# A change to a kernel

A Trainium2 kernel in Tile. Each change is traced through the code before it is run; then its result is given, and at the end why.

## The inputs

From the reference program:

~~~python
D_MODEL = 1024
BATCH = 1
SEQ = 128
DEPTH = 1
DEC_BATCH = 1
DEC_SEQ = 1024
PAST_LEN = 128
GRID_W = 64
MLA_HEADS = 8
Q_LORA = 384
KV_LORA = 256
QK_NOPE = 64
QK_ROPE = 32
V_DIM = 64
QK_SCALE = (QK_NOPE + QK_ROPE) ** -0.5
QBLK = 128
ROPE_BASE = 10000.0
HG_HEADS = 8
HG_DK = 64
HG_DV = 64
CHUNK = 16
D_FF = 2816
EPS = 1e-6
N_MOD = 9
MLA_W = MLA_HEADS * V_DIM
HG_KW = HG_HEADS * HG_DK
HG_W = HG_HEADS * HG_DV
IN_SPLITS = (Q_LORA, KV_LORA, QK_ROPE, HG_KW, HG_KW, HG_KW, HG_W, HG_W, D_MODEL, D_MODEL)
D_IN = Q_LORA + KV_LORA + QK_ROPE + 3 * HG_KW + 2 * HG_W + 2 * D_MODEL
kernel_name = "hybrid_mla_hgrn2_prefix_dit_step"
_drawn_inputs = setup_inputs
def setup_inputs(seed: int = 0) -> dict:
    key = jax.random.key(seed)
    ks = list(jax.random.split(key, 32))
    D = D_MODEL
    def nrm(shape, s=1.0):
        return s * jax.random.normal(ks.pop(), shape, jnp.float32)
    def gain(shape):
        return 1.0 + nrm(shape, 0.1)
    return {
        "x_prompt": nrm((BATCH, SEQ, D)),
        "x_sample": nrm((DEC_BATCH, DEC_SEQ, D)),
        "cache_ckv": nrm((DEC_BATCH, DEPTH, PAST_LEN, KV_LORA)),
        "cache_krope": nrm((DEC_BATCH, DEPTH, PAST_LEN, QK_ROPE)),
        "state_hgrn": nrm((DEC_BATCH, DEPTH, 2, HG_HEADS, HG_DK, HG_DV), 0.5),
        "c": nrm((DEC_BATCH, D)),
        "c_ctx": nrm((D,)),
        "w_ada": nrm((DEPTH, D, N_MOD * D), 0.5 * D ** -0.5),
        "b_ada": nrm((DEPTH, N_MOD * D), 0.01),
        "norm_g": gain((DEPTH, 3, D)),
        "ffn1_w1": nrm((DEPTH, D, D_FF), D ** -0.5),
        "ffn1_w3": nrm((DEPTH, D, D_FF), D ** -0.5),
        "ffn1_w2": nrm((DEPTH, D_FF, D), D_FF ** -0.5),
        "ffn2_w1": nrm((DEPTH, D, D_FF), D ** -0.5),
        "ffn2_w3": nrm((DEPTH, D, D_FF), D ** -0.5),
        "ffn2_w2": nrm((DEPTH, D_FF, D), D_FF ** -0.5),
        "w_in": nrm((DEPTH, D, D_IN), D ** -0.5),
        "q_norm_g": gain((DEPTH, Q_LORA)),
        "w_qb": nrm((DEPTH, Q_LORA, MLA_HEADS * (QK_NOPE + QK_ROPE)), Q_LORA ** -0.5),
        "kv_norm_g": gain((DEPTH, KV_LORA)),
        "w_kvb": nrm((DEPTH, KV_LORA, MLA_HEADS * (QK_NOPE + V_DIM)), KV_LORA ** -0.5),
        "w_up_attn": nrm((DEPTH, MLA_W, D), MLA_W ** -0.5),
        "hg_gamma": nrm((2, DEPTH + 1, HG_KW), 0.5),
        "hg_norm_g": gain((DEPTH, HG_DV)),
        "w_up_rec": nrm((DEPTH, HG_W, D), HG_W ** -0.5),
        "w_out": nrm((DEPTH, D, D), D ** -0.5),
        "final_g": gain((D,)),
    }
def setup_inputs(seed=0):
    import zlib
    import numpy as np
    out = dict(_drawn_inputs(seed))
    spreads = {}
    factors = {'cache_ckv': 8.0,
     'cache_krope': 8.0,
     'state_hgrn': 8.0,
     'b_ada': 2.716,
     'q_norm_g': 8.0,
     'w_qb': 2.747,
     'hg_norm_g': 5.551}
    for name, (base, spread) in spreads.items():
        noise = np.random.default_rng([zlib.crc32(name.encode()), seed]).standard_normal(out[name].shape)
        drawn = base * np.exp(spread * noise) if base else spread * noise
        out[name] = __import__('jax').numpy.asarray(drawn.astype(out[name].dtype))
    for name, factor in factors.items():
        out[name] = (out[name] * factor).astype(out[name].dtype)
    return out
~~~

## The kernel

This version passes the check below. Parts that the changes do not touch are left out, as marked.

~~~python
from contextlib import ExitStack
from functools import partial
from itertools import chain, islice
import concourse.bass as bass
import concourse.tile as tile
from concourse import mybir
from concourse.bass import ts
F32 = mybir.dt.float32
F32R = mybir.dt.float32r
BF16 = mybir.dt.bfloat16
U8 = mybir.dt.uint8
AF = mybir.ActivationFunctionType
ALU = mybir.AluOpType
AX = mybir.AxisListType
PSUM = bass.MemoryType.PSUM
DRAM = bass.MemoryType.DRAM
P = 128
D = 1024
# ... lines 19 to 21 left out
T = TL + TC
TW = T + 8
CW = 384
NCH = T // CW
FF = 2816
NF = FF // P
ORDER = (2, 0, 1)
FINAL = (768, 1152), (0, 512), (512, 768)
G = 32
H = 8
# ... lines 32 to 35 left out
QW = T // 4
QUARTERS = [(q * QW, (q + 1) * QW) for q in range(4)]
QS = 3, 0, 1, 2
QORDER = [QUARTERS[q] for q in QS]
# ... lines 40 to 42 left out
GROUPS = (3, 2), (7, 3), (13, 3)
# ... lines 44 to 72 left out
class Trunk:
    def __init__(self, tc, a, o):
        self.tc, self.nc, self.a, self.o = tc, tc.nc, a, o
    def run(self):
        self.part, self.mode, self.chunks, self.bg = {}, "ffn1", ORDER, iter(())
# ... lines 78 to 98 left out
    def start(self):
        nc, a, pp, fp = self.nc, self.a, self.pp, self.fp
# ... lines 101 to 127 left out
        def sums(k):
            ps = pp.tile([P, P], F32, tag="ps1", bufs=1, name="adap")
# ... lines 130 to 146 left out
        def vectors(k, row):
            ps = pp.tile([P, 2, 2], F32, tag="ps1", bufs=1, name="adat")
# ... lines 149 to 153 left out
            hi, lo = [t[:, k % 4, QW : QW + 2] for t in self.B[QS[0]][k // 4]]
# ... lines 155 to 163 left out
        def unit(j, q, k):
            (wh, wl), (xh, xl), n = ws[j], self.B[q][k // 4], cols[q]
            term = wh[:, k], wl[:, k], xh[:, k % 4, :n], xl[:, k % 4, :n]
            self.mm3(ps[j, q], [term], start=k == 0, stop=k == KT - 1, pin=pin)
        def spin(n):
            p = pp.tile([P, P], F32, tag="ps1", bufs=1, name="warm")
# ... lines 170 to 172 left out
        def stat(c):
            p = pp.tile([P, CW], F32, tag="ps1", bufs=1, name="nps")
# ... lines 175 to 190 left out
        def gate(q):
            t = self.gated[q] = self.slim("sl")
            pin(nc.vector.tensor_mul(t, ps[0, q][:, :QW], self.rs[:, slice(*QUARTERS[q])]))
# ... lines 194 to 198 left out
        ps = {u: self.bank(t, "ps", cols[u[1]]) for u, t in zip(units, homes)}
        spin(8)
        row = sums(0)
        vectors(0, row)
        spin(5)
        for k in range(KT):
            last = k == KT - 1
# ... lines 206 to 210 left out
            sq = [square(k, c, CW) for c in ORDER] if last else [square(k, v, 2 * QW) for v in range(2)]
            if k and not last:
# ... lines 213 to 217 left out
            for n, (j, q) in enumerate(order):
# ... lines 219 to 221 left out
                if not last and n == (4 if k == 0 else 1):
# ... lines 223 to 225 left out
                if last and 2 < n < 6:
# ... lines 227 to 241 left out
        self.pre = ws, (w1, self.hl(next_raw(1), [P, KT, P], nc.vector, pin))
# ... lines 243 to 284 left out
    def ffn_pools(self, st):
# ... lines 286 to 288 left out
        self.fp = st.enter_context(tc.tile_pool(name="fp", bufs=1, reuse_waits="tile"))
        self.pp = st.enter_context(tc.tile_pool(name="pp", bufs=1, space=PSUM, reuse_waits="tile"))
    def hl(self, raw, shape, eng=None, pin=lambda i: i, home=None):
        if home == "half":
            wh, wl = [[self.half(n, F32R)[:, : D // 2] for _ in range(2)] for n in ("wxh", "wxl")]
            for v in range(2):
                src = raw[:, 0, ts(v, D // 2)]
                self.nc.scalar.copy(wh[v], src)
                self.nc.gpsimd.tensor_sub(wl[v], src, wh[v])
            return wh, wl
        if home in ("pieces", "own"):
# ... lines 300 to 303 left out
            for v in range(2):
                k = slice(4 * v, 4 * v + 4)
# ... lines 306 to 324 left out
    def load_w(self, src, kt, m, pin=lambda i: i, home=None, eng=None):
        raw = self.wp.tile([P, kt, m], F32, tag="raw", bufs=2, name="raw")
        pin(self.nc.sync.dma_start(raw, src))
# ... lines 328 to 393 left out
    def rstd(self, r, ps, w=CW, out=None, pin=lambda i: i):
# ... lines 395 to 400 left out
        pin(nc.scalar.activation(r, ps, AF.Ln, bias=self.epst))
# ... lines 402 to 405 left out
    def stat(self, c, k):
        nc = self.nc
        lo, hi = span(c)
        cs, n = slice(lo, hi), hi - lo
# ... lines 410 to 418 left out
    def norm(self, c, i):
        nc = self.nc
        lo, hi = span(c)
        cs = slice(lo, hi)
# ... lines 423 to 425 left out
        last, tail = self.mode == "mix", i == 2 and c == QORDER[-1]
        if last:
# ... lines 428 to 432 left out
        for k in range(KT):
# ... lines 434 to 437 left out
            if last:
# ... lines 439 to 452 left out
            if i == 2:
                q, r, j = self.place(c)
                nc.sync.dma_start(self.hd[r, k % 4][:, 2 * (k // 4) + j], t)
                th, tl = [v[:, k % 4] for v in self.B[q][k // 4]]
# ... lines 457 to 465 left out
    def stat_end(self, c, out=None):
# ... lines 467 to 469 left out
        ps = self.pp.tile([P, hi - lo], F32, tag=self.st[0], bufs=self.st[1], name="nps")
# ... lines 471 to 477 left out
    def split(self, q, k, pin):
        nc = self.nc
        for lo, hi, s in segs(QUARTERS[q]):
            g = self.gs[:, 0, k, s : s + 1]
            xv = self.x[k][:, lo:hi]
            hv, lv = [t[:, k % 4, lo - q * QW : hi - q * QW] for t in self.B[q][k // 4]]
            pin(nc.scalar.activation(hv, xv, AF.Identity, scale=g))
            pin(nc.vector.scalar_tensor_tensor(lv, xv, g, hv, ALU.mult, ALU.subtract))
    def mm3(self, ps, terms, start=True, stop=True, pin=lambda i: i):
# ... lines 487 to 493 left out
    def dense(self, w, c, tag, bufs, m=P):
# ... lines 495 to 500 left out
    def dense_g(self, w, c, tag, bufs, m=P):
        wh, wl = w
        ps = self.pp.tile([m, CW], F32, tag=tag, bufs=bufs, name=tag)
        cs = slice(c * CW, (c + 1) * CW)
# ... lines 505 to 509 left out
    def down(self, ws, hs, gm, c, m, tag="dn", bufs=3):
        nc = self.nc
        lo, hi = span(c)
        cs = slice(lo, hi)
        ps = self.pp.tile([P, hi - lo], F32, tag=tag, bufs=bufs, name=tag)
# ... lines 515 to 532 left out
    def down_last(self, w2, fs, hs, gm, nxt, early={}):
# ... lines 534 to 547 left out
        tail = iter(())
        for c in self.chunks:
            cs = slice(*span(c))
# ... lines 551 to 560 left out
    def down_final(self, ws, hs, gm):
        nc, pin = self.nc, self.tc.keep_in_program_order
        self.lnexp()
        fin = iter(())
        for lo, hi in FINAL:
            n, first, last = hi - lo, (lo, hi) == FINAL[0], (lo, hi) == FINAL[-1]
            steps = (0, 0, 1, 0, 1, 2, 2, 0) if last else (0, 0, 1, 1, 2, 2, 2, 2)
# ... lines 568 to 572 left out
            if first:
                for m in range(3):
                    early[m] = self.pp.tile([P, n], F32, tag="dn", bufs=3, name="dn")
                    self.mm3(early[m], terms(m)[:3], stop=False, pin=pin)
            for m in range(KT):
# ... lines 578 to 580 left out
                else:
                    ps = self.pp.tile([P, n], F32, tag="dn", bufs=3, name="dn")
                    self.mm3(ps, terms(m)[:2], stop=False, pin=pin)
                    if last and m == 2:
# ... lines 585 to 594 left out
                if last and m > 3:
                    pend.append(sq)
                    if m == 4:
                        stat = self.pp.tile([P, n], F32, tag="up", bufs=3, name="nps")
# ... lines 599 to 603 left out
                if not (last and m == 2):
                    for _ in range(steps[m]):
                        next(fin, None)
            if last:
# ... lines 608 to 618 left out
    def final(self, lo, hi, pin, ps=None):
        nc, n = self.nc, hi - lo
        r = self.rs[:, lo:hi]
        if ps is None:
            ps = self.pp.tile([P, n], F32, tag="st", bufs=1, name="nps")
            pin(nc.tensor.matmul(ps, self.ones, r, start=True, stop=True))
        pin(nc.scalar.activation(r, ps, AF.Ln, bias=self.epst))
# ... lines 626 to 651 left out
    def mixer(self):
# ... lines 653 to 659 left out
        with ExitStack() as st:
            self.fp = st.enter_context(tc.tile_pool(name="hp", bufs=1, reuse_waits="tile"))
            self.pp = st.enter_context(tc.tile_pool(name="pp", bufs=1, space=PSUM, reuse_waits="tile"))
            self.st, self.nt, self.hfb = ("sm", 3), ("t", 3), 2
            self.hgrn()
        with ExitStack() as st:
            self.kp = self.fp = st.enter_context(tc.tile_pool(name="kp", bufs=1, reuse_waits="tile"))
            self.pp = st.enter_context(tc.tile_pool(name="pp", bufs=1, space=PSUM, reuse_waits="tile"))
# ... lines 668 to 670 left out
    def proj_g(self, w, c, tag="mm"):
        return self.dense_g(w, c, tag, 3 if tag == "lv" else self.mmb)
# ... lines 673 to 676 left out
    def proj_f(self, i, h, out):
# ... lines 678 to 681 left out
        for c in ORDER:
# ... lines 683 to 687 left out
            for r, o in ((slice(0, 64), 0), (slice(64, P), 1)):
# ... lines 689 to 693 left out
    def proj_q(self, i, out):
        q = out["q"] = self.tt(F32, "q")
        w = self.load_w(self.a["w_in"][i], KT, P, home="pieces" if i == 2 else "low")
        for c in ORDER:
            ps = yield from self.proj_g(w, c, "lv" if i == 2 and c != ORDER[2] else "mm")
# ... lines 699 to 703 left out
    def proj_v(self, i, out):
# ... lines 705 to 707 left out
        for c in ORDER:
            ps = yield from self.proj_g(w, c, "lv" if i == 3 and c != ORDER[0] else "mm")
# ... lines 710 to 713 left out
    def turn_v(self, out, c, t):
        pt = self.pp.tile([P, CW], F32, tag="sm", bufs=3, name="vt")
# ... lines 716 to 724 left out
    def group(self, *steps):
        for s in steps:
            if s is not None:
                next(s, None)
        later, self.later, self.soon = self.later, self.soon, []
        for f in later:
            f()
    def norm_gate(self, pair):
        nc = self.nc
        oT = pair["o"]
        assert pair["no"] == 4
        sq = self.tt(F32, "osq")[:, :T]
        nc.scalar.activation(sq, oT[:, :T], AF.Square)
        held = pair["held"] = []
        def norm():
# ... lines 740 to 742 left out
            pair["normed"] = 1
# ... lines 744 to 746 left out
    def beside(self, work, pair):
        for _ in work:
            yield
            if pair["no"] == 4 and "held" not in pair:
                self.norm_gate(pair)
    def proj_gate(self, i, p, pair):
        nc = self.nc
        if "held" not in pair:
            self.norm_gate(pair)
        oT, held = pair["o"], pair["held"]
# ... lines 757 to 767 left out
        for c in ORDER:
# ... lines 769 to 772 left out
            f = partial(put, slice(c * CW, (c + 1) * CW), s)
            if "normed" in pair:
                f()
            else:
                held.append(f)
            yield
    def proj_sg(self, j):
        w = self.load_w(self.a["w_in"][20 + j], KT, P, home="low")
        for c in ORDER:
            s = self.sigm((yield from self.proj_g(w, c)))
            self.nc.sync.dma_start(self.sg[j // KT, j % KT][:, c * CW : (c + 1) * CW], s)
            yield
    def hgrn(self):
        nc, pin = self.nc, self.tc.keep_in_program_order
        self.mmb = 2
        for tag, n in (("lv", 3), ("mm", 2), ("sm", 3)):
            self.pp.tile([P, 512], F32, tag=tag, bufs=n, name=tag)
        f32 = lambda n, sh: self.fp.tile(sh, F32, name=n)
        A, B = slice(0, 64), slice(64, P)
        self.kr = {m: f32(f"kr{m}", [P, CW]) for m in (8, 16, 32, 64)}
        self.XY = [f32(n, [P, 48, 8]) for n in "XY"]
        self.A1 = [f32(f"A1_{i}", [P, 3, G]) for i in range(2)]
        self.A2 = f32("A2", [P, 3, G])
        self.cnt, self.later, self.soon, self.due, self.sigs = 0, [], [], [], []
        heads = [{} for _ in range(H)]
        pairs = [{} for _ in range(4)]
        sgs = [self.proj_sg(j) for j in range(2 * KT)]
        def feed(h):
            p = h // 2
            r = [self.proj_f(5 * p + h % 2, h, heads[h])]
            if h % 2 == 0:
                r += [self.proj_q(5 * p + 2, pairs[p]), self.proj_v(5 * p + 3, pairs[p])]
            return r
        def scan_of(h):
            p = h // 2
            if h % 2 == 0:
                pairs[p]["o"] = self.tt(F32, "oT")
            d = heads[h]
            d["pair"] = pairs[p]
            d["h"], d["QP"], d["As"] = h, self.tt(F32, "QP"), {}
            d["Gall"] = self.fp.tile([P, 9], F32, tag="Gall", bufs=2, name="Gall")
            return d
        def work_of(h):
            p = h // 2
            work = feed(h + 1) if h + 1 < H else []
            if h and h % 2 == 0:
                work = work + [sgs.pop(), self.beside(sgs.pop(), pairs[p - 1])]
                work += [self.proj_gate(5 * p - 1, p - 1, pairs[p - 1])]
            if not h:
                work.append(fill)
            while len(work) < 4 - (h == 3) + (h == H - 1):
                work.append(sgs.pop())
            return chain(*work)
        pre = iter(())
        f, q, v = feed(0)
        def root_hook():
            next(v)
            next(self.tail)
        self.root_hook = root_hook
        for _ in range(2):
            next(f)
        next(v)
        fill = sgs.pop()
        for t in [*self.kr.values(), *self.A1, self.A2]:
            pin(nc.gpsimd.memset(t, 0.0))
        def rest():
            for g in (q, v, f, q, fill, fill, v, f, q):
                for _ in range(2):
                    yield next(g)
        for i, _ in enumerate(rest()):
            if i < 8:
                next(self.tail)
            if i == 11:
                assert next(self.tail, 1)
                for t in self.XY:
                    pin(nc.vector.memset(t[:, :, 3:4], 1.0))
                d = scan_of(0)
                pre = self.scan_pre(d, ORDER[0])
            next(pre, None)
        for _ in pre:
# ... lines 853 to 862 stand in the diff
                h1, n1 = divmod(p + 1, NCH)
                while min(heads[h1].get("nf", 0), pairs[h1 // 2].get("nq", 0)) <= n1:
                    next(work)
                if n1 == 0:
                    last, d = d, scan_of(h1)
                pre = self.scan_pre(d, ORDER[n1])
            def slots(k):
                for _ in range(k):
# ... lines 871 to 889 stand in the diff
            if i % 2 == 0 and todo:
                self.split_up(todo.pop(0))
        for p in todo:
            self.split_up(p)
        for n, _ in enumerate(self.proj_gate(19, 3, pairs[3])):
            self.tick()
            if n == 0:
                self.group()
        while self.due:
            self.tick()
    def split_up(self, p):
        nc = self.nc
        raw = self.wp.tile([P, KT, P], F32, tag="raw", bufs=2, name="raw")
        for i in range(2):
            nc.sync.dma_start(raw[:, 4 * i : 4 * i + 4], self.a["w_up"][2 * p + i][:, 4:8])
        for i, w in enumerate(self.hl(raw, [P, KT, P], home="low")):
            nc.sync.dma_start(self.wrec[p, i], w.rearrange("p k m -> p (k m)").bitcast(F32))
    def load_up(self, p):
        r = []
        for i, tag in enumerate(("wh", "wl")):
            w = self.wp.tile([P, KT, P], F32R, tag=tag, bufs=3, name=tag)
            self.nc.sync.dma_start(w.rearrange("p k m -> p (k m)").bitcast(F32), self.wrec[p, i])
            r.append(w)
        return r
    def tmp(self, n, bufs=1, sh=(P, CW)):
        return self.fp.tile(list(sh), F32, tag=n, bufs=bufs, name=n)
    def scan_pre(self, d, b):
        nc = self.nc
        fs, q, QP, hh = d["f"], d["pair"]["q"], d["QP"], d["h"] % 2
        A, B = slice(0, 64), slice(64, P)
        c0 = b * CW
        X, Y = self.XY
        tmp = self.tmp
        fv = fs[:, c0 : c0 + CW].rearrange("p (n e) -> p n e", e=8)
        kk = tmp("kk")
        nc.scalar.activation(kk[A], fs[A, c0 : c0 + CW], AF.Copy, scale=-1.0, bias=1.0)
        nc.scalar.activation(kk[B], fs[B, c0 + 1 : c0 + CW + 1], AF.Copy, scale=-1.0, bias=1.0)
        qx = tmp("qx")
        for r in (A, B):
            nc.scalar.copy(qx[r], q[64 * hh : 64 * hh + 64, c0 : c0 + CW])
        yield
        for out, pos, off, eng in ((X, (2, 1, 0), 1, nc.vector), (Y, (4, 5, 6, 7), 0, nc.gpsimd)):
            for n, o in enumerate(pos):
                ov, iv = out[:, :, o : o + 1], fv[:, :, o + off : o + off + 1]
                if n == 0:
                    nc.scalar.copy(ov, iv)
                else:
                    eng.tensor_mul(ov, iv, out[:, :, pos[n - 1] : pos[n - 1] + 1])
        nc.vector.reciprocal(Y[:, :, 0:3], X[:, :, 0:3])
        yield
        nc.vector.reciprocal(X[:, :, 4:8], Y[:, :, 4:8])
        yield
        Kb, Qb, KE = tmp("Kb", 2), tmp("Qb", 2), tmp("KE", 3)
        flat = lambda t: t.rearrange("p n e -> p (n e)")
        for r, x, y in ((A, X, Y), (B, Y, X)):
            nc.vector.tensor_mul(Kb[r], kk[r], flat(x)[r])
            nc.vector.tensor_mul(Qb[r], qx[r], flat(y)[r])
        yield
        TK, TQ, Tm = tmp("TK", 3, (P, 48)), tmp("TQ", 3, (P, 48)), tmp("T8", 3, (P, 48))
        f8 = fs[:, c0 + 8 : c0 + 8 + CW - 7 : 8]
        nc.vector.tensor_copy(TK[A], Y[A, :, 7])
        nc.vector.tensor_copy(TK[B], X[B, :, 0])
        nc.vector.tensor_mul(TQ[A], X[A, :, 0], fv[A, :, 0])
        nc.vector.tensor_mul(TQ[B], Y[B, :, 7], f8[B])
        nc.vector.tensor_mul(Tm, TK, TQ)
        e8 = lambda t: t.rearrange("p (n e) -> p n e", e=8)
        bc = lambda t, m: t.unsqueeze(2).to_broadcast([t.shape[0], t.shape[1], m])
# ... lines 957 to 964 stand in the diff
        A, B = slice(0, 64), slice(64, P)
        c0 = b * CW
        tmp = self.tmp
        if b == ORDER[0]:
            d["dS"] = self.fp.tile([P, 9, 64], F32, tag="dS", bufs=2, name="dS")
            S = d["S"] = self.fp.tile([P, 8, 64], F32, tag="S", bufs=2, name="S")
            nc.sync.dma_start(S[A, 0], self.a["state"][d["h"], 0])
            nc.sync.dma_start(S[B, 7], self.a["state"][d["h"], 1])
        dS = d["dS"]
        A1, A2 = self.A1[self.cnt % 2], self.A2
        self.cnt += 1
        Kb, Qb, KE, Tm = d["pre"]
        Af = d["As"][b] = tmp("Af", 6, (P, 3, P))
        bc = lambda t, m: t.unsqueeze(2).to_broadcast([t.shape[0], t.shape[1], m])
        qp = QP[:, c0 : c0 + CW]
        lv = lambda: self.pp.tile([P, 3, 64], F32, tag="lv", bufs=3, name="lv")
        mb = lambda i: self.mask[:, i].unsqueeze(1).to_broadcast([P, 3, G])
        def products(parts, k, q, blocks):
            for j in range(3):
                kj, qj = k[:, ts(j, P)], q[:, ts(j, P)]
                for ki, qi in blocks:
                    for r, ps in parts:
                        n = qi.stop - qi.start
# ... lines 988 to 1006 stand in the diff
                blocks = [c for k, q in blocks for c in ((k, q), (q, k))]
            products([(slice(0, P), ps)], self.kr[m], qp, blocks)
            if m >= G:
                for k, q in blocks:
                    nc.scalar.copy(Af[k, :, q], ps[k, :, :m])
            tv = Tm.rearrange("p (n h) -> p n h", h=2)
            tL, tR = tv[:, :, 0], tv[:, :, 1]
            Tn = Gall[:, 3 * b : 3 * b + 3] if m == 64 else tmp(f"T{2 * m}", 3, (P, CW // (2 * m)))
            for r, eng, t, side, tt in (
                (A, nc.vector, KE, 0, tR),
                (B, nc.vector, KE, 1, tL),
                (A, nc.gpsimd, qp, 1, tL),
                (B, nc.vector, qp, 0, tR),
            ):
                v = hm(t, m)[r, :, side]
# ... lines 1022 to 1028 stand in the diff
                Ad = tmp("Ad", 2, (P, 3, G))
                nc.vector.tensor_add(Ad, A1, A2)
                for u, _ in diag:
                    nc.scalar.copy(Af[u, :, u], Ad[u])
            Tm = Tn
            yield
        pt = self.pp.tile([P, 3, P], F32, tag="sm", bufs=3, name="kt")
        for j in range(3):
            nc.tensor.transpose(pt[:, j], KE[:, ts(j, P)], self.ident)
        kT = tmp("kT", 2, (P, 3, P))
        nc.scalar.copy(kT, pt)
        yield
        V = d["pair"]["V"]
        assert d["pair"]["nv"] > ORDER.index(b)
        pd = self.pp.tile([P, 3, 64], F32, tag="sm", bufs=3, name="dS")
        for j in range(3):
            for r in (A, B):
                v = V[:, (3 * b + j) * P + 64 * hh : (3 * b + j) * P + 64 * hh + 64]
                nc.tensor.matmul(pd[r, j], kT[:, j, r], v, start=True, stop=True)
        nc.scalar.copy(dS[:, 3 * b : 3 * b + 3], pd)
    def scan_out(self, d):
        nc = self.nc
        h, V, QP, Gall, S, dS = d["h"], d["pair"]["V"], d["QP"], d["Gall"], d["S"], d["dS"]
        A, B = slice(0, 64), slice(64, P)
        nc.sync.dma_start(self.o["st"][h], dS[:, 8])
        for j in range(7):
            for r, s0, s1, g in ((A, j, j + 1, j), (B, 7 - j, 6 - j, 7 - j)):
                nc.vector.scalar_tensor_tensor(S[r, s1], S[r, s0], Gall[r, g : g + 1], dS[r, g], ALU.mult, ALU.add)
        yield
        off = 64 * (h % 2)
        r = slice(off, off + 64)
        for pairs, lows, highs in (((3, 4), (2, 5)), (2, 4), (4, 6)), (((1, 6), (0, 7), (8,)), (0, 2), (6, 9)):
            po = self.pp.tile([P, 3, P], F32, tag="sm", bufs=3, name="po")
            at = lambda t: po[A, t - lows[0]] if t < lows[1] else po[B, t - highs[0]]
            for pair in pairs:
                for t in pair:
                    w = V[:, t * P + off : t * P + off + 64]
                    nc.tensor.matmul(at(t), w, d["As"][t // 3][:, t % 3], start=True, stop=(t == 8))
                for t in pair:
                    if t < 8:
                        nc.tensor.matmul(at(t), S[:, t], QP[:, ts(t, P)], start=False, stop=True)
            for half, (t0, t1) in ((A, lows), (B, highs)):
                pv = po[half, : t1 - t0].rearrange("p a b -> p (a b)")
                nc.scalar.copy(d["pair"]["o"][r, t0 * P : t1 * P], pv)
            d["pair"]["no"] = d["pair"].get("no", 0) + 1
            yield
    def rec_norm(self, c, oT, sq, table):
        nc = self.nc
        cs = slice(c * CW, (c + 1) * CW)
        ps = self.pp.tile([P, CW], F32, tag="sm", bufs=3, name="ops")
        nc.tensor.matmul(ps, self.onesb, sq[:, cs], start=True, stop=True)
        self.rstd(sq[:, cs], ps, pin=lambda i: self.roots.append(self.behind(i, table)))
        nc.vector.scalar_tensor_tensor(oT[:, cs], oT[:, cs], self.hg, sq[:, cs], ALU.mult, ALU.mult)
    def attn(self):
        nc, a, tc = self.nc, self.a, self.tc
        self.mmb = 3
        A, R, R1 = slice(0, 64), slice(64, 96), slice(64, 97)
        f32 = lambda n, sh, dt=F32: self.fp.tile(sh, dt, name=n)
        self.behind(self.lnexp(), *self.sigs[-12:])
        for tag, n in (("mx", 2), ("av", 2), ("tr", 1)):
            self.pp.tile([P, 512], F32, tag=tag, bufs=n, name=tag)
        ck = [(f32(f"ckh{i}", [P, T], F32R), f32(f"ckl{i}", [P, T], F32R)) for i in range(2)]
        ckc = f32("ckc", [P, 2, P])
        ktc = [f32(f"ktc{i}", [96, P]) for i in range(4)]
        with tc.tile_pool(name="np", bufs=1, reuse_waits="tile") as self.fp:
            rope = self.tt(F32, "rope")[:, :TL]
            nc.sync.dma_start(rope, a["rope"])
            krf = self.fp.tile([96, 2, P], F32, name="krf")
            cst = self.fp.tile([P, T], F32, tag="nt", bufs=2, name="cst")[:, : 2 * P]
            cst = cst.rearrange("p (a b) -> p a b", a=2)
            nc.sync.dma_start(cst, a["ckvT"])
            krs = [f32("krh", [P, T], F32R), f32("krl", [P, T], F32R)]
            nc.vector.memset(krs[0][96:97].bitcast(F32), 1.0)
            nc.vector.memset(krs[1][96:97].bitcast(F32), 0.0)
            nc.sync.dma_start(krf[R, 0], a["krT"])
            nc.vector.tensor_copy(krs[0][R, TL:T], krf[R, 0])
            nc.vector.tensor_sub(krs[1][R, TL:T], krf[R, 0], krs[0][R, TL:T])
            for i in range(2):
                nc.scalar.copy(ck[i][0][:, TL:T], cst[:, i])
                nc.gpsimd.tensor_sub(ck[i][1][:, TL:T], cst[:, i], ck[i][0][:, TL:T])
# ... lines 1109 to 1116 left out
            def put_q(i, c, t):
                cs = slice(c * CW, (c + 1) * CW)
# ... lines 1119 to 1128 left out
            prev = iter(())
# ... lines 1130 to 1138 left out
            nc.sync.dma_start(self.o["kr"], krf[R, 1])
# ... lines 1140 to 1148 left out
        with tc.tile_pool(name="ap", bufs=1, reuse_waits="tile") as self.fp:
            self.heads(qn, ck, ckc, KT_, ktc, rope, kv[1], sums)
    def heads(self, qn, ck, ckc, KT_, ktc, rope, w0, sums):
# ... lines 1152 to 1185 left out
        pre = self.preload()
        for h in range(H):
            p = h // 2
            last = h == H - 1
            odd = h % 2
            more = 2 * p + 2 < H
            side = [
                [] if last or not h else [queries(h + 1)],
                ([(values if odd else keys)(p + 1)] if more else []) + [ctx(h)],
            ]
            for j in range(2):
                rm = rowmax(h, 1) if not j else iter(()) if last else rowmax(h + 1, 0)
                sd = weave(side[j])
                for t, _ in enumerate(self.block(h, j, Q[h % 2], kset(h), vset(h))):
# ... lines 1200 to 1202 left out
                    if not more:
                        next(pre, None)
                for _ in chain(rm, sd):
                    pass
        for _ in pre:
# ... lines 1208 to 1210 left out
    def normed(self, i0, n, ones, gain, put):
        nc = self.nc
        ws = [self.load_w(self.a["w_in"][i0 + i], KT, P) for i in range(n)]
        def unit(c):
# ... lines 1215 to 1224 left out
            ps = self.pp.tile([P, CW], F32, tag="mx", bufs=2, name="nps")
# ... lines 1226 to 1234 left out
    def rope_key(self, rope, krs, krf, ktc):
        nc = self.nc
        A, R = slice(0, 64), slice(64, 96)
# ... lines 1238 to 1242 left out
        def unit(c):
            t = self.fp.tile([64, CW], F32, tag="krt", bufs=1, name="krt")
            cs = slice(c * CW, (c + 1) * CW)
            ps = self.pp.tile([P, CW], F32, tag="mm", bufs=self.mmb, name="mm")
# ... lines 1247 to 1276 left out
    def rec_sums(self):
# ... lines 1278 to 1280 left out
        for m in range(KT):
# ... lines 1282 to 1285 left out
            for v in range(2):
                c = ts(v, QW)
                ps = self.pp.tile([P, QW], F32, tag="av", bufs=2, name="ues")
# ... lines 1289 to 1294 left out
    def preload(self):
        nc = self.nc
        for k in (4, 5, 6, 7, 0, 1, 2):
# ... lines 1298 to 1303 left out
            for c in range(NCH):
                cs = slice(c * CW, (c + 1) * CW)
# ... lines 1306 to 1319 left out
    def load_up_all(self, m):
# ... lines 1321 to 1324 left out
        for i, w in enumerate((wh, wl)):
            src = self.wrec[m // 2, i][:, 512 * (m % 2) : 512 * (m % 2) + 512]
            pin(nc.sync.dma_start(w[:, 4:8].rearrange("p k m -> p (k m)").bitcast(F32), src))
# ... lines 1328 to 1338 left out
    def load_kv(self, src):
        raw = self.wp.tile([P, 2, P], F32, tag="raw", bufs=2, name="raw")
        self.nc.sync.dma_start(raw, src)
# ... lines 1342 to 1353 left out
    def values(self, p, ck, ckc, V, vc, w=None, tag=("mx", 2)):
# ... lines 1355 to 1357 left out
        ps = self.pp.tile([P, P], F32, tag=tag[0], bufs=tag[1], name="vps")
# ... lines 1359 to 1362 left out
        for c in range(NCH):
            cs = slice(c * CW, (c + 1) * CW)
            ps = self.pp.tile([P, CW], F32, tag=tag[0], bufs=tag[1], name="vps")
# ... lines 1366 to 1369 left out
            pt = self.pp.tile([P, CW], F32, tag=tag[0], bufs=tag[1], name="vpt")
# ... lines 1371 to 1376 left out
    def keys(self, p, ck, ckc, KT_, ktc, w=None, tag=("mx", 2)):
        nc = self.nc
        raw, wh, wl = w or self.load_kv(self.a["w_kn"][p])
        A = slice(0, 64)
        for c in range(NCH):
            cs = slice(c * CW, (c + 1) * CW)
            ps = self.pp.tile([P, CW], F32, tag=tag[0], bufs=tag[1], name="kps")
            self.mm3(ps, [(wh[:, i], wl[:, i], ck[i][0][:, cs], ck[i][1][:, cs]) for i in range(2)])
            for i in range(2):
                pv = ps[64 * i : 64 * i + 64]
                nc.scalar.copy(KT_[i][0][A, cs], pv)
                nc.vector.tensor_sub(KT_[i][1][A, cs], pv, KT_[i][0][A, cs])
            yield
        ps = self.pp.tile([P, P], F32, tag=tag[0], bufs=tag[1], name="kps")
        for i in range(2):
            nc.tensor.matmul(ps, raw[:, i], ckc[:, i], start=(i == 0), stop=(i == 1))
        for i in range(2):
            nc.scalar.copy(ktc[i][A], ps[64 * i : 64 * i + 64])
        yield
    def queries(self, h, qn, rope, q, qcs, tag=("mx", 2)):
        nc = self.nc
        A, R = slice(0, 64), slice(64, 96)
# ... lines 1399 to 1407 left out
        for c in ORDER:
            cs = slice(c * CW, (c + 1) * CW)
            ps = self.pp.tile([P, CW], F32, tag=tag[0], bufs=tag[1], name="qps")
            self.mm3(ps, [(w[0][:, i], w[1][:, i], qn[i][0][:, cs], qn[i][1][:, cs]) for i in range(3)])
            for lo, hi, g in segs(c):
                v = slice(lo - c * CW, hi - c * CW)
# ... lines 1414 to 1416 left out
                nc.scalar.copy(qh[A, lo:hi], ps[A, v])
                nc.vector.tensor_sub(ql[A, lo:hi], ps[A, v], qh[A, lo:hi])
# ... lines 1419 to 1428 left out
    def rowmax(self, q, kt, j):
        nc = self.nc
        mx = self.fp.tile([P, 4, 3], F32, tag="mx3", bufs=2, name="mx3")
        for qi in range(4):
            qs = ts(4 * j + qi, P)
            for c in range(NCH):
                ps = self.pp.tile([P, CW], F32, tag="mx", bufs=2, name="mps")
# ... lines 1436 to 1440 left out
        pt = self.pp.tile([1, 512], F32, tag="tr", bufs=1, name="mtr")
# ... lines 1442 to 1445 left out
    def av(self):
# ... lines 1447 to 1456 left out
        A, B = (slice(0, 64), slice(64, P)) if o == 0 else (slice(64, P), slice(0, 64))
        ob = self.fp.tile([P, 512], F32, tag="ob", bufs=1, name="ob")
        r = self.fp.tile([P, 512], F32, tag="rc", bufs=1, name="rc")
        nc.scalar.activation(r[A], po[B], AF.Ln)
        nc.scalar.activation(r[A], r[A], AF.Exp, scale=-1.0)
        nc.vector.scalar_tensor_tensor(ob[A], po[B], -1.0, r[A], ALU.mult, ALU.mult)
        nc.vector.tensor_mul(r[A], po[A], r[A])
        nc.vector.scalar_tensor_tensor(ob[A], ob[A], 2.0, r[A], ALU.add, ALU.mult)
        self.put_oat(h, A, ts(j, 512), ob[A])
    def block(self, h, j, q, kt, V):
        nc = self.nc
        qh, ql = q
        R = slice(0, 97)
        qs = ts(j, 512)
        po = self.pp.tile([P, 512], F32, tag="av", bufs=2, name="po")
        for t in range(9):
            ks = ts(t, P)
            ps = self.pp.tile([P, 512], F32, tag="mm", bufs=self.mmb, name="sps")
# ... lines 1475 to 1482 left out
            eng = nc.vector if t % 3 == 2 or (h == H - 1 and j and t % 2) else nc.gpsimd
# ... lines 1484 to 1488 left out
    def head_ctx(self, h, qc, ktc, Vc):
        nc = self.nc
        r = slice(64 * (h % 2), 64 * (h % 2) + 64)
        ps = self.pp.tile([P, P], F32, tag="tr", bufs=1, name="sps")
        nc.tensor.matmul(ps, qc, ktc, start=True, stop=True)
        sm = lambda t: self.fp.tile([P, 1], F32, tag=t, bufs=1, name=t)
        nm, sums = sm("nm"), sm("sums")
        Pt = self.fp.tile([P, P], F32, tag="pc", bufs=1, name="pc")
        nc.vector.tensor_reduce(nm, ps, AX.X, ALU.max, negate=True)
        nc.scalar.activation(Pt, ps, AF.Exp, bias=nm, accum_out=sums)
# ... lines 1499 to 1501 left out
        pt = self.pp.tile([P, P], F32, tag="tr", bufs=1, name="ptc")
# ... lines 1503 to 1505 left out
        po = self.pp.tile([64, P], F32, tag="tr", bufs=1, name="poc")
        nc.tensor.matmul(po, Vc[:, r], Pt, start=True, stop=True)
        nc.scalar.copy(Pt[r], po)
        self.put_oat(h, r, slice(TL, T), Pt[r])
# ... lines 1510 to 1516 left out
    def bank(self, tag, name, n=QW):
        return self.pp.tile([P, n], F32, tag=tag, bufs=3 if tag in ("up", "dn") else 1, name=name)
    def merge(self):
# ... lines 1520 to 1525 left out
        gates, parts = [], iter([(m, c) for m in range(KT) for c in (QORDER if m else first)])
        def load_g(n=1):
            for m, c in islice(parts, n):
                g = self.half("g").rearrange("p (i n) -> p i n", i=2)
                pin(nc.sync.dma_start(g, self.sg[:, m, :, slice(*c)].rearrange("i p n -> p i n")))
# ... lines 1531 to 1540 left out
        def up(m):
# ... lines 1542 to 1545 left out
            for n, c in enumerate(QORDER if m else first):
                cs = slice(*c)
# ... lines 1548 to 1585 left out
    def alloc_b(self, l):
# ... lines 1587 to 1589 left out
        self.B = [[(new(q, "bh"), new(q, "bl")) for _ in range(2)] for q in range(4)]
        self.hd = self.dp.tile([2, 4, P, 4, QW], F32, name=f"hd{l}")
    def whole(self):
        nc = self.nc
        for k in range(KT):
# ... lines 1595 to 1599 left out
            for r in range(2):
                for j, q in enumerate(PAIRS[r]):
                    nc.sync.dma_start(self.hd[r, k % 4][:, 2 * (k // 4) + j], t[:, slice(*QUARTERS[q])])
            yield
    def rewrite(self, q):
# ... lines 1605 to 1607 left out
        for h in (1,) if j else (0, 1):
            for v in range(2):
                t = self.half("hb").rearrange("p (k n) -> p k n", k=2)
                nc.sync.dma_start(t, self.hd[r, 2 * v : 2 * v + 2][:, :, 2 * h + j].rearrange("k p n -> p k n"))
                hi, lo = [w[:, 2 * v : 2 * v + 2, :QW] for w in self.B[q][h]]
                nc.scalar.copy(hi, t)
                nc.vector.tensor_sub(lo, t, hi)
    def sums(self):
        nc = self.nc
        self.X = [{}, {}]
        for r, (q0, q1) in enumerate(PAIRS):
# ... lines 1619 to 1622 left out
            X[1], X[2], X[3] = self.B[q0][0], self.B[q0][1], self.B[q1][1]
# ... lines 1624 to 1631 left out
        for n, (r, k) in enumerate(steps):
            X = self.X[r]
            B = [v[:, j * QW : (j + 1) * QW] for v in t for j in range(2)]
# ... lines 1635 to 1638 left out
            nc.vector.tensor_sub(S[0], B[1], B[0])
            nc.vector.tensor_sub(S[2], B[3], B[1])
            nc.vector.tensor_sub(S[1], B[3], S[0])
            nc.vector.tensor_sub(S[3], B[2], S[1])
# ... lines 1643 to 1650 left out
    def put(self, dst, src):
        self.nc.sync.dma_start(dst, src)
    def plain_block(self, l, f, ws, after):
# ... lines 1654 to 1659 left out
        for j, q in order:
# ... lines 1661 to 1664 left out
            else:
                ps = self.bank("up", "ps", n)
                for h in range(2):
                    xh, xl = self.B[q][h]
# ... lines 1669 to 1677 left out
            if j == 0:
# ... lines 1679 to 1681 left out
                else:
                    if not early:
                        nc.vector.tensor_mul(s[q], ps[:, :QW], self.rs[:, slice(*QUARTERS[q])])
# ... lines 1685 to 1689 left out
            else:
                if l:
                    nc.vector.tensor_mul(s[q], ps, s[q])
                else:
                    t = self.fp.tile([P, CW], F32, tag="hf", bufs=self.hfb, name="hf")[:, :QW]
                    nc.vector.tensor_mul(t, ps[:, :QW], self.rs[:, slice(*QUARTERS[q])])
                    for lo, hi, g in segs(QUARTERS[q]):
                        v = slice(lo - q * QW, hi - q * QW)
# ... lines 1698 to 1703 left out
    def fast_ops(self, l, fs):
        nc = self.nc
        raws, n = [None, None], 0
        def load(f, i):
            t = raws[i] = self.wp.tile([P, 2, 512], F32, tag="raw", bufs=2, name="raw")
            for v, (j, h) in enumerate((((0, 0), (1, 0)), ((1, 1), (0, 1)))[i]):
                src = self.a["w13"][l, f, j][:, 4 * h : 4 * h + 4].rearrange("p k m -> p (k m)")
                nc.sync.dma_start(t[:, v], src)
# ... lines 1712 to 1714 left out
        for j, f in enumerate(fs):
            (a11, a21), (a22, a12) = [(t[:, 0], t[:, 1]) for t in raws]
            s1, s2 = [self.half("ws")[:, :512] for _ in range(2)]
            src = {1: a11, 6: s2, 7: a21, 5: s1, 2: a12, 4: a22, 3: a12}
            pre = {
# ... lines 1720 to 1723 left out
            for i in PRODUCTS:
                for o, x, y, op in pre.get(i, ()):
# ... lines 1726 to 1731 left out
                nc.scalar.copy(wh, src[i])
                nc.vector.tensor_sub(wl, src[i], wh)
# ... lines 1734 to 1736 left out
    def fast_block(self, f, r):
# ... lines 1738 to 1744 left out
        for i in PRODUCTS:
# ... lines 1746 to 1751 left out
            for k in range(4):
                for v, (w, x) in enumerate(((wh, xh), (wh, xl), (wl, xh))):
                    first = home == i and k == 0 and v == 0
                    last = k == 3 and v == 2
                    nc.tensor.matmul(ps, w[:, k], x[:, k, :QW], start=first, stop=last, skip_group_check=home != i)
# ... lines 1757 to 1821 left out
    def down_ops(self, w2):
# ... lines 1823 to 1827 left out
        def load(u, key):
# ... lines 1829 to 1834 left out
            if key in (1, 5, 3):
# ... lines 1836 to 1838 left out
                if key == 1:
                    src = rows_of(f, n, 0, m)
                else:
                    src = self.wsum[j : j + n][:, :, m, {5: 1, 3: 3}[key]].rearrange("k p d -> p k d")
                nc.sync.dma_start(t, src)
                nxt[u, key] = t
            elif key == 6:
                t = part(self.wp.tile([P, 1024], F32, tag="raw", bufs=2, name="raw"), 2)
                for v, kind in enumerate((2, 0)):
                    src = rows_of(f, n, 0, 4 * v + m)
                    if not own:
                        src = self.wsum[j : j + n][:, :, m, kind].rearrange("k p d -> p k d")
                    nc.sync.dma_start(t[:, v], src)
# ... lines 1852 to 1860 left out
        for u, (g, n, m) in enumerate(units):
            load(u + 1, 6)
            load(u + 1, 2)
            if g == len(GROUPS) - 1 and m:
# ... lines 1865 to 1869 left out
                pre = {
# ... lines 1871 to 1875 left out
            else:
                pre = {}
            for i in PRODUCTS:
                for o, x, y, op in pre.get(i, ()):
                    nc.gpsimd.tensor_tensor(o, x, y, op)
                src = nxt.pop((u, i))
# ... lines 1882 to 1884 left out
                nc.scalar.copy(wh, src)
                nc.vector.tensor_sub(wl, src, wh)
# ... lines 1887 to 1912 left out
    def down_sweep(self, g, m, X, ops, made, gm, S, after):
        nc = self.nc
        n = GROUPS[g][1]
        first, last = g == 0, g == len(GROUPS) - 1
        banks = {}
        def add(mi, q, src, new=None):
            for lo, hi, s in segs(QUARTERS[q]):
                xv, v = self.x[mi][:, lo:hi], slice(lo - q * QW, hi - q * QW)
                if first and new and mi % 4 == 3:
                    if new == "act":
                        nc.scalar.activation(xv, src[:, v], AF.Identity, scale=self.modt[:, gm, mi, s : s + 1])
                    else:
                        nc.vector.tensor_scalar(xv, src[:, v], self.modt[:, gm, mi, s : s + 1], None, ALU.mult)
                    continue
                nc.vector.scalar_tensor_tensor(xv, src[:, v], self.modt[:, gm, mi, s : s + 1], xv, ALU.mult, ALU.add)
        for i in PRODUCTS:
            wh, wl = made.pop(0)
            for r, (q0, q1) in enumerate(PAIRS):
# ... lines 1931 to 1942 left out
                elif i in (1, 6):
                    nc.vector.tensor_add(ps if i == 6 and last else u, ps, u)
                    if i == 6 and last:
# ... lines 1946 to 1958 left out
    def down_fast(self, w2, X, xg, ops, made, load_x, load_h, split_h, gm, nxt):
# ... lines 1960 to 1963 left out
        for g, (f, n) in enumerate(GROUPS):
            new = {} if g else X
            last = g == len(GROUPS) - 1
            for m in range(KT // 2):
                if m == 2 and not last:
# ... lines 1969 to 1974 left out
                def after():
# ... lines 1976 to 1981 left out
                    if m == KT // 2 - 1 and not last or g and not m:
                        for _ in range(2):
                            next(xg, None)
                    if m == KT // 2 - 1 and not last:
                        pass
                    elif last:
# ... lines 1988 to 2011 left out
    def ffn_fast(self, l, gm, nxt):
# ... lines 2013 to 2020 left out
        sums, ops, made = iter(()), iter(()), []
        steps = iter(()) if l else self.whole()
        for f in range(plain):
            ws = self.pre[f] if l == 0 and f < 2 else [
# ... lines 2025 to 2049 left out
        self.B = None
# ... lines 2051 to 2082 left out
        sums = self.pair_weights(w2) if l else iter(())
# ... lines 2084 to 2149 left out
def layout(inp):
    import numpy as np
    f = lambda n: np.asarray(inp[n])
    tiles = lambda w: np.ascontiguousarray(
        w.reshape(w.shape[0] // P, P, -1, P).transpose(2, 1, 0, 3)
    )
# ... lines 2156 to 2159 left out
    gam = f("hg_gamma").reshape(2, 2, H, 64)
    a["vecs"] = np.concatenate(
        [
# ... lines 2163 to 2168 left out
            gam[:, 0].transpose(0, 2, 1).reshape(P, H),
            gam[:, 1].transpose(0, 2, 1).reshape(P, H),
# ... lines 2171 to 2182 left out
    qc, kvc, kr, hq, hff, hfb, hi, hgt, ga, gr = [wi[:, o[i] : o[i + 1]] for i in range(10)]
# ... lines 2184 to 2192 left out
    a["w_kr"] = np.concatenate([kr, kr[:, swap]], 1).reshape(KT, P, 64).transpose(1, 0, 2)
    wq = f("w_qb")[0].reshape(384, H, 96)
    wq = np.concatenate([wq, wq[:, :, 64:][:, :, swap]], 2)
    a["w_qb"] = wq.reshape(3, P, H, P).transpose(2, 1, 0, 3)
    wk = f("w_kvb")[0].reshape(2, P, H, 2, 64)
# ... lines 2198 to 2224 left out
    same = lambda b: s // b == t // b
# ... lines 2226 to 2228 left out
_OUTS = {
    "yT": (KT, P, T),
    "ckv": (P, 2, P),
    "kr": (32, P),
    "st": (H, P, 64),
}
def kernel(**inputs):
# ... lines 2236 to 2251 left out
    return (
# ... lines 2253 to 2255 left out
        c(g["kr"].T[None, None]),
        c(g["st"].reshape(H, 2, 64, 64).transpose(1, 0, 2, 3)[None, None]),
    )
~~~

## The check

Each version is built for the chip and then run in the instruction-level simulator with its race detector on. The run must end, and the outputs must be finite and agree with the reference within bounds. A version can fail by a data race, a semaphore race, a deadlock, NaN or inf, wrong values, a read of memory that it has not written, or a refusal by the build. The simulator fills memory that was never written with NaN and refuses most reads of bytes that still belong to an earlier tile. Tile gives a tile its slot at its first write; tiles of one tag take their slots in the order in which the code first writes them, while other ready work may be reordered; a deadlock over slots is found when the kernel is built. The race detector takes semaphore waits and drains, with what follows from them, as order. Queue order serves between TensorE's matmuls and transposes, except in the row-tile case below; on another engine it does not order a compute instruction's write after an earlier compute instruction's read, whatever the distance. It also counts as data races, when nothing orders them, two engines on one PSUM bank and 32-partition quadrant, reads included; two matmuls from different row tiles of one tiling mode into one bank and quadrant; and two Pool instructions in which different Q7 cores both read or both write the same 16 partitions, the cores being counted from each operand's start partition. A wait on an engine's compute instruction covers its earlier compute instructions. Most reads of SBUF or PSUM bytes last written under another tensor's name are refused, padding included.

## Change 1, to the kernel above

~~~diff
--- before.py
+++ after.py
@@ -853,10 +853,10 @@
             pass
         self.group()
         work = chain.from_iterable(map(work_of, range(H)))
-        old = cur = out = last = None
-        for p in range(H * NCH + 1):
+        older = old = cur = out = last = None
+        for p in range(H * NCH + 2):
             h, n = divmod(p, NCH)
-            old, cur, pre = cur, None, iter(())
+            older, old, cur, pre = old, cur, None, iter(())
             if h < H:
                 cur = self.scan_lev(d, ORDER[n])
             if p + 1 < H * NCH:
@@ -871,19 +871,16 @@
                     next(work, None)
                     next(pre, None)
                     self.tick()
-            self.group(old, cur)
-            slots(3)
-            self.group(old, cur, old, out)
-            slots(2 + p % 2)
-            self.group(cur, out, old)
+            self.group(older, old, cur)
             out = None
-            if p and n == 0:
+            if p > 1 and n == 1:
                 out = self.scan_out(last if h < H else d)
                 next(out)
-            slots(2)
+            slots(4)
+            self.group(out, old, cur, out, old)
+            slots(3 + p % 2)
             for _ in pre:
                 pass
-        self.group(out, out)
         todo = list(range(KT // 2))
         for i, _ in enumerate(work):
             self.tick()
@@ -957,8 +954,13 @@
         qp = QP[:, c0 : c0 + CW]
         nc.vector.tensor_tensor(e8(KE), e8(Kb), bc(TK, 8), ALU.mult)
         nc.gpsimd.tensor_tensor(e8(qp), e8(Qb), bc(TQ, 8), ALU.mult)
+        self.key_half(KE, 8)
         d["pre"] = Kb, Qb, KE, Tm
         yield
+    def key_half(self, KE, m):
+        kr, src = [t.rearrange("p (n h m) -> p n h m", h=2, m=m) for t in (self.kr[m], KE)]
+        for r, side in ((slice(0, 64), 0), (slice(64, P), 1)):
+            self.nc.scalar.copy(kr[r, :, side], src[r, :, side])
     def scan_lev(self, d, b):
         nc = self.nc
         QP, hh, Gall = d["QP"], d["h"] % 2, d["Gall"]
@@ -988,19 +990,14 @@
                         nc.tensor.matmul(ps[ki, j, :n], kj[r, ki], qj[r, qi], start=True, stop=True)
         diag = [slice(u, u + G) for u in range(0, P, G)]
         diag = list(zip(diag, diag))
-        pair = (A, lv()), (B, lv())
+        both = self.pp.tile([P, 2, 3, 64], F32, tag="lv", bufs=3, name="lv")
+        pair = (A, both[:, 0]), (B, lv())
         products(pair, Kb, Qb, diag)
         for dst, mi, (_, ps) in zip((A1, A2), (0, 1), pair):
             nc.vector.copy_predicated(dst, mb(mi), ps[:, :, :G])
         hm = lambda t, m: t.rearrange("p (n h m) -> p n h m", h=2, m=m)
-        def key_half(m):
-            kr = self.kr[m]
-            nc.scalar.copy(hm(kr, m)[A, :, 0], hm(KE, m)[A, :, 0])
-            nc.scalar.copy(hm(kr, m)[B, :, 1], hm(KE, m)[B, :, 1])
-        key_half(8)
-        yield
         for li, m in enumerate((8, 16, 32, 64)):
-            ps = lv()
+            ps = both[:, 1] if m == 8 else lv()
             blocks = diag
             if m >= G:
                 blocks = [(slice(u, u + m), slice(u + m, u + 2 * m)) for u in range(0, P, 2 * m)]
@@ -1022,7 +1019,7 @@
                 eng.tensor_tensor(v, v, bc(tt[r], m), ALU.mult)
             nc.vector.tensor_mul(Tn, tL, tR)
             if m < 64:
-                key_half(2 * m)
+                self.key_half(KE, 2 * m)
             if m < G:
                 nc.vector.copy_predicated(A1, mb(2 + li), ps[:, :, :G])
             if m == 16:
~~~

### Trace

1. Hunks in order.
- Hunk 1: the scan loop runs `H * NCH + 2` = 26 trips and keeps a third generator, `older`.
- Hunk 2: two `group` calls per trip instead of three; `scan_out` starts at `n == 1`; the trailing `self.group(out, out)` is gone.
- Hunk 3: `key_half` becomes a method; `key_half(KE, 8)` moves to the end of `scan_pre`, writing `kr[8]`.
- Hunk 4: a PSUM tile `both` [P, 2, 3, 64], tag "lv", replaces the A tile; the first `yield` of `scan_lev` is removed.
- Hunk 4, too: level 8 writes `both[:, 1]` instead of a fresh `lv()`.
- Hunk 5: the call is renamed to `self.key_half`.

2. Steps of `scan_lev` after the change. Step 1 covers the pair products and level 8. Steps 2, 3 and 4 cover levels 16, 32 and 64. Step 5 is the transposes. Step 6 is `pd` and the copy into `dS`, then the generator ends.
Trip p: the first group gives `cur` step 1 and the second gives step 2. Trip p+1, as `old`: step 3 in the first group, steps 4 and 5 in the second (`old` is listed twice). Trip p+2, as `older`: step 6. All six steps run. The last generator starts at p=23 and ends at p=25, the last trip.

3. Is `scan_out` traced after its inputs? Head 0 has generators p=0, 1, 2. The last finishes in the first group of p=4, where n=1, and `scan_out` is made just after that group. `last` was set at p=2 (n1=0) to head 0 and changes at p=5, so p=4 picks head 0. At p=25, h=8 and `d` is head 7. `next(out)` runs the state recurrence, and `group(out, old, cur, out, old)` runs both output halves, so `no` gains 2 per head. No trailing group is needed.

4. The shared `kr[m]`. `kr[8]` is written at the end of `scan_pre` in trip p-1 and read at step 1 in trip p. The next write comes later in trip p. `kr[16]`: written in step 1, read in step 2 of the same trip. `kr[32]`: written in step 2 (second group of p), read in step 3 (first group of p+1), rewritten in the second group of p+1. `kr[64]`: written in step 3, read in step 4 of the same trip. Each read sees its own generator's data, and these are cross-engine dependencies on one tile, which Tile tracks. The memsets of `self.kr.values()` are traced before `i == 11` starts the first `scan_pre`, so the zero halves exist.

5. `A1`, `A2`. `A1[cnt % 2]` and `A2` are written in step 1 and read by `tensor_add(Ad, A1, A2)` in step 2 of the same trip. The next step 1 comes a trip later. The lifetime is short enough.

6. Slot counts. `KE` (3 slots): the tile for p is written in trip p-1 and last read in trip p+1, while the tile for p+2 is written in trip p+1; three live at most. `Af` (6 slots): head 0's three are last read in the second group of p=4. `Af` of p=3, 4 make five. `QP` of head h is read at 3h+4, and head h+2's is first written in trip 3h+5. Its slot count is left out. `S`, `dS` and `Gall` (2 slots): head h+2 writes from 3h+6 on. Tag "lv" now takes two tiles at step 1 instead of three over two steps. No cycle over slots shows.

7. Size and addresses of `both`. 2·3·64·4 = 1536 bytes per partition, inside one 2 KiB bank. `both[:, 0]` is bytes 0 to 767 and `both[:, 1]` bytes 768 to 1535 of the same bank. Every matmul has `start=True, stop=True`, so a later start clears bits only and leaves the data of `both[:, 0]`; no accumulation is open. Values are unaffected.

8. Which matmuls write that bank? From `nc.tensor.matmul(ps[ki, j, :n], kj[r, ki], qj[r, qi], ...)`:
- Part A: r = 0:64, so K=64, ki of width 32, output to `both[ki, 0, j, :32]` in quadrants 0 to 3. Row tile at 0, 64 rows.
- Part B: r = 64:128, row tile at 64, output to a separate `lv()` tile, another bank.
- Level 8: `products([(slice(0, P), ps)], self.kr[m], qp, blocks)`, K=128, output to `both[ki, 1, j, :32]`, the same bank and quadrants as part A.
The Trainium skill, page "PSUM — Partial Sum Buffer", states that two TensorE writes from different row tiles of one tiling mode into one bank and quadrant collide. Is that the case here? A and B, the two row tiles of the 64-row mode, remain in different banks. Part A and level 8 share a bank, but both start at row 0 and use different tiling modes (64×32 against 128×32). The check's condition needs different row tiles of one mode, so this pair does not meet it. The same page says matmuls start and complete in program order, so these writes land in issue order.

9. VectorE against TensorE in that bank. `copy_predicated(dst, mb(mi), ps[:, :, :G])` reads `both[:, 0]` on all four quadrants, and the level 8 matmuls then write `both[:, 1]`. The bytes are disjoint but the bank is the same, which the page above counts as a collision when unordered. Both accesses are to the one tile `both`, and Tile serializes any same-bank pair of two engines within a tensor. The level 8 matmuls wait for the VectorE read, and the later `copy_predicated(A1, mb(2 + li), ...)` waits for those matmuls. That wait chain also puts part A before level 8 by semaphore: A matmuls, VectorE read, level 8 matmuls. This reinforces step 8.

10. Reads of `both`. Only `[:, :, :G]` of each half is read, and the four diagonal blocks cover all 128 partitions for each j. Nothing unwritten is read.

11. Asserts. `nv > ORDER.index(b)` now fires a trip later, which is easier to meet. `proj_gate` can call `norm_gate`, which asserts `pair["no"] == 4`. Pair 0 reaches 4 in the second group of p=7, formerly around p=6 to 7. `work_of(2)` puts `feed(3)` and two gate projections before `proj_gate`. Work per trip stays 7 + p%2 steps. The step counts in `dense_g` and `proj_f` are left out. With several steps per chunk, `proj_gate` lies past p=7. Pair 3 reaches 4 at p=25, before `proj_gate(19, ...)`.

12. `group` calls drop from three to two per trip, so the `later`/`soon` queues drain more slowly. What fills them is left out.

13. Weighing. No fault follows from the printed lines. The riskiest new access is level 8 writing `both[:, 1]` in the bank VectorE reads through `both[:, 0]`; it is closed by `ps = both[:, 1] if m == 8 else lv()` keeping both in one tile, which Tile serializes by bank. The residual risks are the `no == 4` assert and the deferred queues. The forecast is a pass.

Verdict before the run: it passes the check (chance of passing: 70 in 100).

### Result

The version passed the check. It also gave the right result on a Trainium2 chip.

## Why change 1 passed

A near version failed with a data race:

~~~text
PsumBankConflict: PSUM bank conflict (core 0): PE WRITE(lv_9564) and the earlier PE WRITE(lv_9564) both use PSUM bank 2, partitions 0-31, and nothing orders them: the earlier instruction is PE instruction #5796 and engine PE is only synchronized with PE instructions through #5723. PSUM collision: two Tensor Engine matmuls from different row tiles (stationary operands at SBUF partitions 0 and 64, tiling mode 64x32) write the same PSUM bank quadrant (partitions 0-31 and 0-31) without ordering. The PE array runs different row tiles of one tiling mode concurrently; on trn2 this is NRT error 1004 (PSUM_COLLISION) at 4 or more fp32 columns per matmul and silently wrong sums at 1-2 columns.
[cut]
~~~

From that version to this one:

~~~diff
--- before.py
+++ after.py
@@ -992,5 +992,5 @@
         diag = list(zip(diag, diag))
         both = self.pp.tile([P, 2, 3, 64], F32, tag="lv", bufs=3, name="lv")
-        pair = (A, both[:, 0]), (B, both[:, 1])
+        pair = (A, both[:, 0]), (B, lv())
         products(pair, Kb, Qb, diag)
         for dst, mi, (_, ps) in zip((A1, A2), (0, 1), pair):
@@ -998,5 +998,5 @@
         hm = lambda t, m: t.rearrange("p (n h m) -> p n h m", h=2, m=m)
         for li, m in enumerate((8, 16, 32, 64)):
-            ps = lv()
+            ps = both[:, 1] if m == 8 else lv()
             blocks = diag
             if m >= G:
~~~

The tightest place is the PSUM tile `both`. It holds 2·3·64·4 = 1536 bytes per partition, so both halves lie in one 2 KiB bank. In `products`, the loop `for r, ps in parts` issues the A and B matmuls of each block back to back. Their stationary operands `kj[r, ki]` start at partitions 0 and 64, and their outputs cover the same partitions `ki`.

The near version had `pair = (A, both[:, 0]), (B, both[:, 1])`. Its message matches this: one tile `lv_9564`, bank 2, partitions 0-31, stationary operands at 0 and 64, tiling mode 64x32. The rule is stated by the message and by the Trainium skill, page "PSUM — Partial Sum Buffer": different row tiles must not write one bank and quadrant unordered. The message limits the rule to row tiles of one tiling mode.

`(B, lv())` gives B its own live tile, and so its own bank. The spare half goes to level 8 through `ps = both[:, 1] if m == 8 else lv()`. Those matmuls use `slice(0, P)`, start at row 0 as A does, and contract 128 rows, so the rule is not met. VectorE's `copy_predicated` read of `both[:, 0]` shares the tile with them, and Tile serializes two engines on one bank of a tile. The chip run gave the right result.

The trace in hindsight. Step 8 decided it: A and B stay in separate banks, the split whose absence failed the near version. Step 13 ranked the VectorE and TensorE pair as riskiest, while the only conflict a run shows is the row-tile one.

Step 11 is incomplete in "Work per trip stays 7 + p%2 steps". That counts only the `slots` calls; the `while` loop over `nf` and `nq` can call `next(work)` further. Step 11 is also wrong to allow p=6 in "formerly around p=6 to 7": before the change, trip 6 only ran the first `next(out)` for head 1, and pair 0 reached `no == 4` in the third group of p=7.

Steps 6 (`self.tt`), 11 (`dense_g`, `proj_f`) and 12 (the deferred queues) rested on left-out lines, and step 11 guessed where `proj_gate` falls. The pass settles them: the `no == 4` assert held, the slots sufficed, and the outputs agreed.

To carry over. When a change packs several matmul outputs into one PSUM tile, list the start partition and row count of each writer's stationary operand. Two row tiles of one tiling mode that write the same quadrant with nothing to order them need separate banks, which separate tiles give.
